# A change to a kernel

A Trainium2 kernel in raw Bass. Each change is traced through the code before it is run; then its result is given, and at the end why.

## The inputs

From the reference program:

~~~python
D_MODEL = 1024
BATCH = 1
SEQ = 256
DEPTH = 2
N_MIXERS = 3
N_HEADS = 8
HEAD_DIM = D_MODEL // N_HEADS
ROT_DIM = HEAD_DIM // 4
ROPE_THETA = 500000.0
MOBA_BLOCK = 256
MOBA_TOPK = 3
Q_CHUNK = 16
POOL_WINDOWS = (2, 4, 8, 16)
N_POOL_GROUPS = len(POOL_WINDOWS)
POOL_GROUP_DIM = D_MODEL // N_POOL_GROUPS
CONV_WIDTH = 3
D_FF = 4 * D_MODEL
NORM_EPS = 1e-6
NEG_INF = -1e30
DEPTH_2 = 1
N_MEM = 256
SSD_EXPAND = 2
D_INNER = SSD_EXPAND * D_MODEL
SSD_HEAD_DIM = 64
SSD_HEADS = D_INNER // SSD_HEAD_DIM
SSD_GROUPS = 4
SSD_STATE = 128
CONV_WIDTH_2 = 4
SSD_CHUNK = 128
XBC_DIM = D_INNER + 2 * SSD_GROUPS * SSD_STATE
MLA_HEADS = 16
QK_NOPE_DIM = 64
QK_ROPE_DIM = 32
QK_HEAD_DIM = QK_NOPE_DIM + QK_ROPE_DIM
V_HEAD_DIM = 64
Q_LORA_RANK = 384
KV_LORA_RANK = 256
ROPE_THETA_2 = 10000.0
Q_BLOCK = 128
XA_HEADS = 4
XA_HEAD_DIM = D_MODEL // XA_HEADS
N_EXPERT_GROUPS = 4
EXPERTS_PER_GROUP = 8
N_EXPERTS = N_EXPERT_GROUPS * EXPERTS_PER_GROUP
TOP_K = 2
D_EXPERT = 256
def setup_inputs(seed=0):
    out = dict(first_inputs(seed))
    for name, value in second_inputs(seed + 1).items():
        if name != "x":
            out[name + "_2"] = value
    return out
def setup_inputs(seed=0):
    import zlib
    import numpy as np
    out = dict(_drawn_inputs(seed))
    spreads = {}
    factors = {'conv_b_2': 2.972,
     'ssd_norm_2': 3.568,
     'q_a_norm_2': 5.51,
     'kv_a_norm_2': 8.0,
     'norm_xattn_2': 8.0,
     'norm_mem_2': 8.0,
     'norm_moe_2': 3.189,
     'b_router_group_2': 6.037,
     'b_router_expert_2': 7.08,
     'norm_final_2': 2.809}
    for name, (base, spread) in spreads.items():
        noise = np.random.default_rng([zlib.crc32(name.encode()), seed]).standard_normal(out[name].shape)
        drawn = base * np.exp(spread * noise) if base else spread * noise
        out[name] = jnp.asarray(drawn.astype(out[name].dtype))
    for name, factor in factors.items():
        out[name] = (out[name] * factor).astype(out[name].dtype)
    return out
~~~

## The kernel

This version passes the check below. Parts that the changes do not touch are left out, as marked.

~~~python
import math
from contextlib import ExitStack
import numpy as np
import concourse.bass as bass
from concourse import mybir
F32 = mybir.dt.float32
F32R = mybir.dt.float32r
BF16 = mybir.dt.bfloat16
I32 = mybir.dt.int32
ALU = mybir.AluOpType
ACT = mybir.ActivationFunctionType
AX_X = mybir.AxisListType.X
P = 128
TOK = 256
TB = TOK // P
D = 1024
KT = D // P
EPS = 1e-6
# ... lines 19 to 35 left out
NE = EG * EPG
# ... lines 37 to 42 left out
O_GM = O_GS + D
# ... lines 44 to 49 left out
ROWS = P // 2
# ... lines 51 to 55 left out
LAST_START = 2 * TOK - ROWS
# ... lines 57 to 186 left out
def plan():
# ... lines 188 to 263 left out
    c.fill_each("nat", 4, (0, 1, 2, 3))
    c.fill(4, "logits", 0)
    c.fill(5, "rank", 0)
    return c
def build_two_blocks(nc, a, out):
    c = plan()
    W, FILL, SPLIT = c.loads, c.fills, c.split
    with ExitStack() as ctx:
# ... lines 272 to 287 left out
        with nc.sbuf_tensor("expert_rows", [P, 2 * KT * TOK], F32) as x_plain:
# ... lines 289 to 311 left out
        eps_col = sb("eps_col", [P, 3])
# ... lines 313 to 323 left out
        psum = ctx.enter_context(nc.psum_tensor("psum", [P, 8, 512], F32))
        ytab = nc.dram_tensor("result_rows", (2 * TOK, D), F32, kind="Internal").ap()
# ... lines 326 to 354 left out
        v1 = at(A_V1, TB, D)
# ... lines 356 to 371 left out
        vh = at(A_VH, TB, D)
        xq, xk, xv = at(A_XQ, KT, TOK), at(A_XK, KT, TOK), at(A_XV, TB, D)
        sgate = at(A_SG, 2, 512)
        sq_late = at(A_LATE, KT, TOK)
        xin = at(A_OUT, TB, D)
        mem_in = at(A_MIN, TB, D)
        gain_ones = at(A_GAINS, KT, P)
        GU, DN = KT * 2 * DE, 2 * D
        ring_slots = [moe_raw[:, GU * i:GU * (i + 1)] for i in range(3)] + [results[:, 4 * D:8 * D]]
# ... lines 381 to 410 left out
        squares_out = results[:, 0:2 * D].rearrange("p (i t) -> p i t", i=2 * TB)
# ... lines 412 to 414 left out
        cols_by_place = results[:, 0:4 * D].rearrange("p (k j) -> p k j", k=KT)
        xe = x_plain[:, 0:2 * D].rearrange("p (b e k t) -> p b e k t", b=2, e=2, k=KT)
# ... lines 417 to 419 left out
        y_back = results[:, 0:4 * D].rearrange("p (c b d) -> p c b d", c=2, b=TB)
        y_sum = results[:, 4 * D:6 * D].rearrange("p (b d) -> p b d", b=TB)
        final_row = moe_raw[:, 0:D]
        before = cb_sb[:, 0:P]
        before_bits, ones_bits = (cb_sb[:, P + 64 * i:P + 64 * (i + 1)].bitcast(BF16) for i in range(2))
        mask_bits = kpe[:, 192:224].bitcast(BF16).rearrange("p (b e) -> p b e", b=TB)
        full = [sem(f"full{b}") for b in range(8)]
        made = [sem(f"made{b}") for b in range(8)]
        w_in = [sem(f"w_in{s}") for s in range(SLOTS)]
        s = {n: sem(n) for n in (
# ... lines 430 to 436 stand in the diff
            "gate_silu", "z_high", "z_low", "srec_ready", "p_second", "dt_ready", "conv_done", "xw_ready", "cs_ready", "ea_ready", "dec_ready",
            "m_ready", "y_ready", "z_tanh", "ssd_roots", "key_in", "kpe_copied", "kpe_roped", "rope_raw", "roped", "tables_moved", "hi_ready",
            "lo_ready", "units_done", "hid_high", "o_high", "both_ready", "latent_high", "latent_low",
            "folded", "fold_step", "acum_high", "acum_low", "row_ready", "x_summed", "root_first",
            "conv_first", "col_ready", "y_scaled", "xt_ready", "xh_ready", "out_stored", "rt_sub",
            "rt_exp", "dt_u", "dt_e", "angle", "sines")}
# ... lines 443 to 446 left out
        def bank(b):
            return psum[:, b, :]
# ... lines 449 to 488 left out
        for name, n in (("logits", EG + NE), ("gmax", 1), ("gs", EG), ("geq", EG), ("gcand", EG), ("gm", 1),
                        ("goh", EG), ("pick", NE), ("ein", EPG), ("v1", 1), ("eq1", EPG), ("cand", EPG), ("m", 1),
                        ("oh1", EPG), ("rest", EPG), ("v2", 1), ("ds", 1), ("eq2", EPG), ("oh2", EPG), ("ge", EG),
                        ("de", 1), ("gsum", 1), ("gw", 1), ("dsum", 1), ("w1", 1), ("w2", 1), ("mask", NE),
# ... lines 493 to 496 left out
        rope_flat = rope_b[:].rearrange("p b t -> p (b t)")
        final_rstd = rope_b[:, 1, :]
        chosen = rope_flat[:, 0:4 * NE].rearrange("p (c b e) -> p c b e", c=2, b=TB)
        placed = rope_flat[:, 4 * NE:8 * NE].rearrange("p (c b e) -> p c b e", c=2, b=TB)
        over, over_sum, upto, start_e = (rope_flat[:, (8 + i) * NE:(9 + i) * NE] for i in range(4))
        per_expert, before_e = rope_flat[:, 12 * NE:13 * NE], rope_flat[:, 13 * NE:14 * NE]
        place = rope_flat[:, 15 * NE + 4:15 * NE + 8]
        window_at, end_row = kpe[:, 0:SLOTS_ALL], kpe[:, SLOTS_ALL:2 * SLOTS_ALL]
        first_more, more_no, more_any, more_tmp8 = (kpe[:, 80 + 2 * MORE * i:80 + 2 * MORE * (i + 1)] for i in range(4))
        row_at, inside, not_past = (kpe[:, 112 + NB * i:112 + NB * (i + 1)] for i in range(3))
        row_in = kpe[:, 172:173]
# ... lines 508 to 513 stand in the diff
        def half_views(n, half):
            key, kind = SPLIT[n]
            slot = W[key][0]
            stage, j = key
            if kind == "k":
                src = ring[:, slot, half * UNIT:(half + 1) * UNIT].rearrange("p (k c) -> p k c", k=4)
            else:
                down = stage[:3] == "mlp" and (j == 2 * FC - 1 or (j and j % 2 == 0))
                kt, width = (2, D) if down or stage in ("kvb", "sout") else (3, 4 * QK) if stage == "qb" else (KT, TOK)
# ... lines 523 to 548 left out
        def _(sp):
            def rows_of(w, n):
                return w.rearrange("(k p) n -> p k n", p=P)[:, :, n]
            def wait_free(freed):
# ... lines 553 to 556 left out
                else:
                    b, _, n, _ = FILL[freed]
# ... lines 559 to 628 left out
            for j in range(2):
                load("kvb", j, rows_of(a["w_kv_b_2"][0], slice(j * D, (j + 1) * D)), D)
            so = a["w_ssd_out_2"][0].rearrange("(c k p) n -> c p k n", p=P, k=2)
            for j in range(8):
                load("sout", j, so[j], D)
# ... lines 634 to 637 left out
            b, _, n_o, _ = FILL["O", H1 + MH + XH - 1]
# ... lines 639 to 664 left out
            sp.dma_start(final_row, a["norm_final_2"].rearrange("(o d) -> o d", o=1).to_broadcast([P, D])).then_inc(
# ... lines 666 to 673 left out
        def _(pe):
            def open_bank(*key):
                b, n, _, _ = FILL[key]
# ... lines 677 to 679 left out
            def wait_made(*key):
                b, n, _, _ = FILL[key]
# ... lines 682 to 780 left out
            def mlp(i):
                stage = f"mlp{i}"
                u, first = FILL[stage, "first"]
# ... lines 784 to 866 left out
            def wo1_part(j, ks):
                b = open_bank("wo1", j) if ks[0] == 0 else FILL["wo1", j][0]
# ... lines 869 to 890 left out
            sums_bank = FILL["norm", 2][0]
# ... lines 892 to 1062 left out
            for part in range(4):
# ... lines 1064 to 1066 left out
                for tb in range(TB):
                    t = slice(tb * P, (tb + 1) * P)
                    key = ("vh", part // 2 * 2 + tb)
                    b = FILL[key][0] if part % 2 else open_bank(*key)
# ... lines 1071 to 1150 left out
            attention(CROSSED, scores3, values3, CROSS, meanwhile3)
            def turn_x(j):
                wait_made("xo", j)
                for k in (2 * j, 2 * j + 1):
                    for tb in range(TB):
                        key = ("nat", 2 * tb + j // 2)
                        b = open_bank(*key) if k % 4 == 0 else FILL[key][0]
# ... lines 1158 to 1163 stand in the diff
                for k in (2 * j, 2 * j + 1):
                    for tb in range(TB):
                        mm = pe.matmul(bank(b)[:, tb * (EG + NE):(tb + 1) * (EG + NE)],
                                       sq[:, k, tb * P:(tb + 1) * P], router_w[:, k, :],
                                       start=(k == 0 and tb == 0), stop=(k == KT - 1), skip_group_check=True)
                if j == KT // 2 - 1:
                    mm.then_inc(full[b], 1)
# ... lines 1171 to 1179 left out
            def warm(count):
                for _ in range(count):
                    pe.matmul(bank(7), zeros[:, 0:P], zeros[:], start=True, stop=True)
            warm(28)
            b = open_bank("rank", 0)
# ... lines 1185 to 1187 left out
            first_twice = mask_bits[:, 0:1, :].to_broadcast([P, 2, NE])
            pe.matmul(bank(b)[:, 0:2 * NE], before_bits, masks, start=True, stop=False, skip_group_check=True)
            pe.matmul(bank(b)[:, NE:3 * NE].rearrange("p (o e) -> p o e", o=2), ones_bits, first_twice, start=False,
                      stop=False, skip_group_check=True)
            pe.matmul(bank(b)[:, 2 * NE:3 * NE], ones_bits, mask_bits[:, 1, :], start=False, stop=True,
                      skip_group_check=True).then_inc(full[b], 1)
            def sorted_part(k, tb, half, start, stop):
# ... lines 1195 to 1225 stand in the diff
                        slot_landed(pe, "gate_up", n, e)
                for k in range(4 * part, 4 * part + 4):
                    for e in range(2):
                        mm = pe.matmul(bank2(buf)[ROWS * e:ROWS * (e + 1)], xe[:, buf, e, k, :],
                                       gate_up_of(n, e)[:, :, k * DE:(k + 1) * DE], start=(k == 0), stop=(k == KT - 1),
                                       skip_group_check=True)
# ... lines 1232 to 1240 left out
            def down(n):
# ... lines 1242 to 1246 left out
                for half in range(2):
                    y = bank(4 + 2 * (n % 2) + half)
                    for k in range(2):
                        for e in range(2):
                            rows = slice(ROWS * e, ROWS * (e + 1))
                            mm = pe.matmul(y[rows, :], acts[:, n % 2, k, rows],
                                           down_of(n, e)[:, k * D + half * 512:k * D + (half + 1) * 512],
# ... lines 1254 to 1265 left out
        def _(act):
            def wait_full(*key):
                b, _, n, by_units = FILL[key]
                act.wait_ge(s["units_done"] if by_units else full[b], n)
                return b
            def wait_made(*key):
                b, n, _, _ = FILL[key]
                act.wait_ge(made[b], n)
            fed = [0]
            def high_half(n, half, it=0, body=0):
# ... lines 1276 to 1283 left out
                for src, high, _ in half_pieces(n, half):
                    ins = act.activation(high, src, ACT.Copy)
# ... lines 1286 to 1290 left out
            def copy_out(dst, *key, view=None):
                b = wait_full(*key)
                act.activation(dst, view(b) if view else bank2(b), ACT.Copy).then_inc(made[b], 1)
            def norm_parts(n, k0=0, k1=KT):
                place = PLACE.get(n, sq)
                for k in range(k0, k1):
# ... lines 1297 to 1300 left out
                    act.activation(PARTS.get(n, (xh, xl))[0][:, k, :], place[:, k, :], ACT.Copy,
                                   scale=0.5 if n == "merged" else 1.0).then_inc(s["xh_ready"], 1)
            def column_scaled(dst, *key):
                b = wait_full(*key)
                for tb in range(TB):
                    ins = act.activation(dst[:, tb, :], bank2(b)[:, tb, :], ACT.Copy, scale=std_col[:, 1, tb:tb + 1])
                ins.then_inc(made[b], 1)
            def direct_parts(n, k0, k1):
                for k in range(k0, k1):
                    if k % 2 == 0:
                        wait_made(NORM[n][5], k // 2)
                    act.activation(PARTS.get(n, (xh, xl))[0][:, k, :], x[:, k, :], ACT.Copy,
                                   scale=gain_of(n, k)).then_inc(s["xh_ready"], 1)
            def late_square(j):
                act.activation(sq_late[:, 2 * j:2 * j + 2, :], x[:, 2 * j:2 * j + 2, :],
                               ACT.Square).then_inc(s["sq_ready"], 1)
# ... lines 1317 to 1319 left out
            def squares(n, only=None):
                src, _, _, _, _, after = NORM[n]
                for j, (k0, k1) in enumerate(PIECES[n]):
# ... lines 1323 to 1326 left out
                    elif n == 6:
                        wait_made("small", 0)
                        wait_made("small", 1)
                    elif n == 7:
# ... lines 1331 to 1334 left out
                    act.activation(sq[:, first + k0:first + k1, :], src[:, k0:k1, :],
                                   ACT.Square).then_inc(s["sq_ready"], 1)
            def root(n):
# ... lines 1338 to 1340 left out
                act.activation(std[:, 0, :], bank(b)[:, 0:TOK], ACT.Sqrt, bias=eps_col[:, 0:1],
# ... lines 1342 to 1351 left out
            def attention(at, segments, high, meanwhile=None):
                prob, probT = PROB[at], PROB_T[at]
                for i in range(at.heads + at.o_lag):
                    if i < at.heads:
                        n = at.first + i
                        act.wait_ge(s["att_max"], 2 * (n + 1))
                        for e, (c0, c1) in enumerate(segments):
                            act.activation(prob[:, i % at.bufs, c0:c1], prob[:, i % at.bufs, c0:c1], ACT.Exp,
                                           bias=smax[:, n % 3, e:e + 1],
                                           accum_out=ssum[:, n % 3, e:e + 1]).then_inc(s["exp_done"], 1)
# ... lines 1362 to 1367 left out
                    if at.shared and i < at.heads:
                        n, (c0, c1) = at.first + i, segments[1]
                        act.wait_ge(s["srec_ready"], i + 1)
                        act.activation(prob[:, i % at.bufs, c0:c1], prob[:, i % at.bufs, c0:c1], ACT.Copy,
# ... lines 1372 to 1375 left out
                    if n >= 0 and n % at.pair == at.pair - 1:
                        b = wait_full("O", at.lead(n))
                        dst, src = high(n // at.pair, b)
                        act.activation(dst, src, ACT.Copy).then_inc(s["o_high"], 1)
# ... lines 1380 to 1382 left out
            act.activation(std_col[:, 0, 0:1], eps_col[:, 0:1], ACT.Copy)
# ... lines 1384 to 1393 left out
            def input_high(k0, k1):
                for k in range(k0, k1):
                    b = wait_full("xT", k // 2)
                    act.activation(xh[:, k, :], bank2(b)[:, k % 2, :], ACT.Copy,
# ... lines 1398 to 1403 left out
            for tb in range(TB):
                act.activation(sq_late[:, 4 * tb:4 * tb + 4, :], xin[:, tb, :].rearrange("p (k t) -> p k t", k=4),
                               ACT.Square, accum_out=ssum[:, 0, tb:tb + 1]).then_inc(s["x_summed"], 1)
            feed(2)
            act.wait_ge(s["x_summed"], TB)
            act.activation(std_col[:, 0, :], ssum[:, 0, :], ACT.Sqrt, bias=eps_col[:, 0:1],
                           scale=1.0 / D).then_inc(s["root_first"], 1)
            feed(1)
            def rope1_back(p):
                act.wait_ge(s["roped"], p + 1)
                for q in range(2):
                    j = 2 * p + q
                    act.activation(qk[0:ROT, 2 * j:2 * j + 2, :], rope_raw[q * ROT:(q + 1) * ROT, p % 2],
                                   ACT.Copy).then_inc(s["rope_done"], 1)
            for j in range(8):
# ... lines 1419 to 1423 left out
                act.activation(rope_raw[q * ROT:(q + 1) * ROT, j // 2 % 2], qk[0:ROT, 2 * j:2 * j + 2, :],
                               ACT.Copy).then_inc(s["rope_raw"], 1)
                if j < 7:
                    feed(1)
                if j == 1:
# ... lines 1429 to 1431 left out
                    act.activation(std_col[:, 0, 0:1], eps_col[:, 0:1], ACT.Exp)
# ... lines 1433 to 1453 left out
            def mlp_hidden(i):
                u, first = FILL[f"mlp{i}", "first"]
                def step(it, n, last=False):
# ... lines 1457 to 1464 left out
                    act.activation(hid_h[:, b, :], sgate[:, b, :], ACT.Copy).then_inc(s["hid_high"], 1)
# ... lines 1466 to 1472 left out
                if i:
                    act.activation(gain_ones[:, :, 0:64], consts[:, C_ONE:C_ONE + 64].rearrange(
                        "p (o t) -> p o t", o=1).to_broadcast([P, KT, 64]), ACT.Copy)
                    for k in range(KT):
                        ins = act.activation(gain_ones[:, k, 64:P], consts[:, C_ONE:C_ONE + 64], ACT.Square,
# ... lines 1478 to 1480 left out
                    act.activation(gain_ones[:, :, 64:P], gain_ones[:, :, 64:P], ACT.Relu,
                                   bias=eps_col[:, 0:1]).then_inc(s["gains_set"], 1)
# ... lines 1483 to 1493 left out
            act.activation(std_col[:, 0, :], bank(b)[:, 0:TB], ACT.Sqrt, bias=eps_col[:, 0:1],
                           scale=1.0 / D).then_inc(made[b], 1)
# ... lines 1496 to 1503 left out
            for j in range(KT // 2):
                direct_parts("raw", 2 * j, 2 * j + 2)
                act.activation(sq[:, 2 * j:2 * j + 2, :], x[:, 2 * j:2 * j + 2, :], ACT.Square).then_inc(s["sq_ready"], 1)
            feed(2)
            b = wait_full("norm", 4)
            for r in (slice(0, 64), slice(64, P)):
                ins = act.activation(std[r, 2, :], bank(b)[64:P, 0:TOK], ACT.Sqrt, bias=eps_col[r, 1:2], scale=1.0 / D)
            ins.then_inc(s["both_ready"], 1)
            for r in (slice(0, 64), slice(64, P)):
                ins = act.activation(final_rstd[r, :], bank(b)[0:64, 0:TOK], ACT.Sqrt, bias=eps_col[r, 0:1], scale=1.0 / D)
# ... lines 1514 to 1517 left out
            for table in (sin_t, cos_t):
                act.activation(table[0:64, :], table[64:P, :], ACT.Copy).then_inc(s["tables_moved"], 1)
# ... lines 1520 to 1535 left out
            for j in range(12):
# ... lines 1537 to 1544 left out
                if j == 5:
                    act.wait_ge(s["xn_ready"], XN_NO[6])
                    for n in (6, 7):
                        b = wait_full("norm", n)
                        act.activation(std[:, n - 5, :], bank(b)[:, 0:TOK], ACT.Sqrt, bias=eps_col[:, 0:1],
                                       scale=1.0 / (NORM[n][1] * P)).then_inc(made[b], 1)
                if j == 8:
# ... lines 1552 to 1554 left out
                    for i in range(2):
                        act.activation(unit_pair[SH * i:SH * (i + 1), :],
                                       consts[SH * i:SH * (i + 1), C_ID + SH * i:C_ID + SH * (i + 1)], ACT.Copy)
                    act.activation(acum_parts[0:SH, :], dta[:, 1, :], ACT.Copy).then_inc(s["acum_high"], 1)
            conv_silu(11)
            copy_out(dtn[:], "dtT", 0, view=lambda b: bank(b)[:, 0:5 * SH].rearrange("p (a h) -> p a h", a=5))
            act.activation(std_col[:, 0, 0:1], eps_col[:, 0:1], ACT.Exp)
# ... lines 1562 to 1568 left out
            for g in range(NG):
# ... lines 1570 to 1605 left out
                if g == NG - 1:
                    act.activation(xh[:, 0:3, :], qa, ACT.Copy).then_inc(s["latent_high"], 1)
                    act.activation(xh[:, 3:5, :], ckv, ACT.Copy).then_inc(s["latent_high"], 1)
# ... lines 1609 to 1612 left out
            for j in range(4):
# ... lines 1614 to 1616 left out
                act.activation(heads_of(qh, j)[:, :, 0, :], bank2(b)[0:NOPE], ACT.Copy)
                act.activation(heads_of(qh, j)[:, :, 1, :], bank2(b)[NOPE:P], ACT.Copy).then_inc(made[b], 1)
# ... lines 1619 to 1621 left out
            def ssd_roots():
                wait_made("norm", 12)
                act.activation(std[:], std[:], ACT.Sqrt, bias=eps_col[:, 2:3],
                               scale=1.0 / (4 * P)).then_inc(s["ssd_roots"], 1)
                b = wait_full("norm", 13)
                act.activation(cb_sb[:], bank(b)[:, 0:TOK], ACT.Sqrt, bias=eps_col[:, 2:3],
                               scale=1.0 / (4 * P)).then_inc(made[b], 1)
                act.activation(std_col[:, 0, 1:2], eps_col[:, 0:1], ACT.Exp)
            def z_high(j):
# ... lines 1631 to 1633 left out
                act.activation(hid_h[:, j % 2, :].rearrange("p (k t) -> p k t", k=2), zs[:, 2 * j:2 * j + 2, :],
                               ACT.Copy).then_inc(s["z_high"], 1)
            for part in range(4):
                if part % 2 == 0:
                    b = wait_full("kh", part)
                    act.activation(heads_of(kh, part)[:, :, 0, :], bank2(b)[0:NOPE], ACT.Copy)
                    act.activation(heads_of(kh, part)[:, :, 1, :], bank2(b)[NOPE:P], ACT.Copy).then_inc(made[b], 1)
# ... lines 1641 to 1680 left out
                feed(2)
            def meanwhile3(i):
                if i < 3:
                    queries(i + 1)
                if i < 2 or i == 3:
                    values_of(min(i + 1, 3))
            values_of(0)
# ... lines 1688 to 1702 stand in the diff
            act.wait_ge(s["scaled_x"], 4)
            for tb in range(TB):
                wait_full("nat", 2 * tb)
                wait_full("nat", 2 * tb + 1)
                act.activation(x_nat[:, tb, :], psum[:, 2 * tb:2 * tb + 2, :].rearrange("p b t -> p (b t)"),
                               ACT.Copy).then_inc(s["nat_copied"], 1)
            act.wait_ge(s["rstd_ready"], 1)
            for tb in range(TB):
                act.wait_ge(s["nat_copied"], tb + 1)
                act.activation(nat_parts[:, 0, tb, :], x_nat[:, tb, :], ACT.Copy,
                               scale=rstd[:, tb:tb + 1]).then_inc(s["nat_high"], 1)
            act.activation(std_col[:, 0, 0:1], eps_col[:, 0:1], ACT.Exp)
# ... lines 1715 to 1717 left out
            def window_first(n, at=None):
                if n >= 2:
                    act.wait_ge(s["gates_full"], n - 1)
                at = first_column(n) if at is None else at
                act.activation(xe[:, n % 2, 0], cols_by_place[:, :, bass.ds(at, ROWS)],
                               ACT.Copy).then_inc(s["window_first"], 1)
# ... lines 1724 to 1727 left out
                act.activation(silu_out[n % 2][:], bank(n % 2)[:, 0:DE], ACT.Silu).then_inc(s["silu_done"], 1)
            def copy_y(n):
                act.wait_ge(s["y_full"], 2 * n + 1)
                if n >= 2:
                    act.wait_ge(y_stored[n % 2], 16 * (n // 2))
                act.activation(y_rows[:, n % 2, 0:512], bank(4 + 2 * (n % 2)), ACT.Copy).then_inc(s["y_first"], 1)
            for k in range(0, KT, 2):
# ... lines 1735 to 1747 stand in the diff
            act.activation(rt("de"), rt("ds"), ACT.Exp).then_inc(s["rt_exp"], 1)
            act.activation(roots[:, 3:4], eps_col[:, 0:1], ACT.Silu)
            for n in range(1, NB + 1):
                silu(n - 1)
                if n + 1 < NB:
                    if ORDER[n + 1] == PAIRS:
                        act.wait_ge(s["windows_ready"], 2)
                    window_first(n + 1)
# ... lines 1756 to 1758 left out
            act.activation(roots[:, 0:1], eps_col[:, 0:1], ACT.Sqrt)
            for tb in range(TB):
                for half in range(2):
                    part = slice(half * 512, (half + 1) * 512)
                    act.wait_ge(s["y_scaled"], 8 + 3 * tb + 2 + half)
                    act.activation(y_back[:, 0, tb, part], y_sum[:, tb, part], ACT.Square,
                                   accum_out=sums[:, 2 * half + tb:2 * half + tb + 1]).then_inc(s["final_sums"], 1)
                act.wait_ge(s["half_mean"], 2 + tb)
                act.wait_ge(s["final_sums"], 2 * tb + 2)
                act.activation(roots[:, 2 + tb:3 + tb], sums[:, 2 + tb:3 + tb], ACT.Sqrt, bias=half_mean[:, tb:tb + 1],
                               scale=1.0 / D).then_inc(s["final_root"], 1)
        @block.vector
        def _(dve):
            steps = [0]
            def link(ins):
                steps[0] += 1
                ins.then_inc(s["dve_step"], 1)
                dve.wait_ge(s["dve_step"], steps[0])
            def wait_full(*key):
                b, _, n, by_units = FILL[key]
                dve.wait_ge(s["units_done"] if by_units else full[b], n)
                return b
            def wait_made(*key):
                b, n, _, _ = FILL[key]
# ... lines 1783 to 1918 left out
            dve.memset(eps_col[:, 0:1], EPS)
            dve.memset(eps_col[:, 1:2], EPS * EPS)
            link(dve.memset(eps_col[:, 2:3], 4 * EPS))
# ... lines 1922 to 1928 left out
            def input_low(k0, k1):
                for k in range(k0, k1):
                    dve.wait_ge(s["xh_ready"], k - k % 2 + 2)
                    x_turned = bank2(FILL["xT", k // 2][0])[:, k % 2, :]
# ... lines 1933 to 2004 left out
            def mlp_square(i):
                u, first = FILL[f"mlp{i}", "first"]
# ... lines 2007 to 2038 left out
                def add_scaled(j):
                    dve.wait_ge(s["y_scaled"], 4 * i + j + 1)
                    pair = x[:, 2 * j:2 * j + 2, :]
                    dve.tensor_tensor(pair, pair, scaled[j % 2], ALU.add).then_inc(made[FILL[f"mlp{i}y", j][0]], 1)
# ... lines 2043 to 2155 left out
            def z_silu(j):
                dve.wait_ge(s["z_tanh"], j + 1)
                b = FILL["z", j][0]
# ... lines 2159 to 2319 left out
            dve.wait_ge(s["before_ready"], 1)
            dve.memset(ones_bits, 1.0)
            dve.tensor_tensor(before_bits, before, ident, ALU.subtract).then_inc(s["before_ready"], 1)
            for j in range(4):
                add_to_x("xo", j)
                wait_made("xo", j)
                for k in (2 * j, 2 * j + 1):
# ... lines 2327 to 2334 stand in the diff
            def nat_low(tb):
                dve.wait_ge(s["nat_high"], tb + 1)
                dve.scalar_tensor_tensor(nat_parts[:, 1, tb, :], x_nat[:, tb, :], rstd[:, tb:tb + 1],
                                         nat_parts[:, 0, tb, :].bitcast(F32), ALU.mult,
                                         ALU.subtract).then_inc(s["nat_low"], 1)
            def first_of(eq, n, iota, cand, m, onehot):
                link(dve.scalar_tensor_tensor(cand, eq, -float(n), iota, ALU.mult, ALU.add))
# ... lines 2342 to 2346 left out
            lg = rt("logits")
# ... lines 2348 to 2354 left out
            link(dve.tensor_reduce(rt("gmax"), glog, AX_X, ALU.max))
            link(dve.tensor_tensor(rt("geq"), glog, spread(rt("gmax"), EG), ALU.is_equal))
            first_of(rt("geq"), EG, iota[:, :, 0:EG], rt("gcand"), rt("gm"), rt("goh"))
            pick = rt("pick").rearrange("p b (g e) -> p b g e", g=EG)
            goh4 = rt("goh").rearrange("p b (g o) -> p b g o", o=1).to_broadcast([P, TB, EG, EPG])
            link(dve.tensor_tensor(pick, lg[:, :, EG:].rearrange("p b (g e) -> p b g e", g=EG), goh4, ALU.mult))
            link(dve.tensor_reduce(rt("ein"), pick.rearrange("p b g e -> p b e g"), AX_X, ALU.add))
            link(dve.tensor_reduce(rt("v1"), rt("ein"), AX_X, ALU.max))
            link(dve.tensor_tensor(rt("eq1"), rt("ein"), spread(rt("v1"), EPG), ALU.is_equal))
            first_of(rt("eq1"), EPG, iota, rt("cand"), rt("m"), rt("oh1"))
            link(dve.scalar_tensor_tensor(rt("rest"), rt("oh1"), NEG, rt("ein"), ALU.mult, ALU.add))
            link(dve.tensor_reduce(rt("v2"), rt("rest"), AX_X, ALU.max))
            link(dve.tensor_tensor(rt("eq2"), rt("rest"), spread(rt("v2"), EPG), ALU.is_equal))
            first_of(rt("eq2"), EPG, iota, rt("cand"), rt("m"), rt("oh2"))
            for choice in range(2):
                eight = rt(f"oh{choice + 1}").rearrange("p b (o e) -> p b o e", o=1).to_broadcast([P, TB, EG, EPG])
# ... lines 2371 to 2377 stand in the diff
            numbers = consts[:, C_IOTA:C_IOTA + NE]
            def same(t, *shape):
                return t.rearrange("p (o e) -> p o e", o=1).to_broadcast([P, shape[0], NE])
# ... lines 2381 to 2387 stand in the diff
            link(dve.tensor_reduce(place.rearrange("p (c b) -> p c b", c=2), placed, AX_X, ALU.add))
            dve.wait_ge(s["gain_in"], 32)
            for tb in range(TB):
                dve.tensor_scalar(sort[:, tb, :], iota_row, place[:, tb:tb + 1], None, ALU.is_equal).then_inc(s["sort_ready"], 1)
# ... lines 2392 to 2397 stand in the diff
            dve.tensor_tensor(rt("gs"), glog, spread(rt("gmax"), EG), ALU.subtract).then_inc(s["rt_sub"], 1)
            dve.tensor_tensor(rt("ds"), rt("v2"), rt("v1"), ALU.subtract).then_inc(s["rt_sub"], 1)
            def first_column(n):
                slot = 2 * ORDER[n] + 1
                return dve.value_load(window_ids[0:1, slot:slot + 1], min_val=0, max_val=LAST_START)
            def window_second(n, at=None):
                if n >= 2:
                    dve.wait_ge(s["gates_full"], n - 1)
                at = first_column(n) if at is None else at
                dve.tensor_copy(xe[:, n % 2, 1], cols_by_place[:, :, bass.ds(at, ROWS)]).then_inc(s["window_second"], 1)
            for k in range(1, KT, 2):
# ... lines 2409 to 2421 stand in the diff
            def rows_inside(first, blocks):
                half = [slice(ROWS * e, ROWS * (e + 1)) for e in range(2)]
                slots = slice(2 * blocks.start, 2 * blocks.stop)
                for r, at in zip(half, by_halves(window_at[:, slots])):
                    ins = dve.tensor_scalar(row_at[r, blocks], at, row_in[r, :], None, ALU.add)
                link(ins)
                for r, begin in zip(half, by_halves(first)):
                    dve.tensor_tensor(inside[r, blocks], row_at[r, blocks], begin, ALU.is_ge)
                for r, end in zip(half, by_halves(end_row[:, slots])):
                    ins = dve.tensor_tensor(not_past[r, blocks], end, row_at[r, blocks], ALU.is_gt)
# ... lines 2432 to 2435 left out
                dve.tensor_tensor(slot_rows[:, blocks], inside[:, blocks], row_at[:, blocks],
                                  ALU.add).then_inc(s["ids_ready"], 1)
            def first_rows():
                dve.tensor_copy(row_in[0:ROWS, :], consts[0:ROWS, C_ROW:C_ROW + 1])
                dve.tensor_scalar(row_in[ROWS:P, :], consts[ROWS:P, C_ROW:C_ROW + 1], -float(ROWS), None, ALU.add)
                link(dve.scalar_tensor_tensor(end_row[:, 0:NE], start_e, float(ROWS), upto, ALU.add, ALU.min))
                rows_inside(start_e, slice(0, PAIRS))
            def places():
                dve.tensor_copy(place_ids[:], place).then_inc(s["places_ready"], 1)
            def mixing_weights():
                dve.wait_ge(s["rt_exp"], 2)
                link(dve.tensor_reduce(rt("gsum"), rt("ge"), AX_X, ALU.add))
                link(dve.reciprocal(rt("gw"), rt("gsum")))
                link(dve.tensor_scalar(rt("dsum"), rt("de"), 1.0, None, ALU.add))
                link(dve.reciprocal(rt("w1"), rt("dsum")))
                link(dve.tensor_tensor(rt("w2"), rt("de"), rt("w1"), ALU.mult))
                link(dve.tensor_tensor(rt("w1"), rt("w1"), rt("gw"), ALU.mult))
                link(dve.tensor_tensor(rt("w2"), rt("w2"), rt("gw"), ALU.mult))
            def more_blocks(part):
# ... lines 2455 to 2457 left out
                if part == 0:
                    link(dve.tensor_tensor(per_expert, upto, start_e, ALU.subtract))
                    link(dve.tensor_scalar(over, per_expert, ROWS + 0.5, None, ALU.is_gt))
                    link(dve.scalar_tensor_tensor(over, per_expert, 2 * ROWS + 0.5, over, ALU.is_gt, ALU.add))
                    link(dve.scalar_tensor_tensor(over, per_expert, 3 * ROWS + 0.5, over, ALU.is_gt, ALU.add))
                    link(dve.tensor_tensor_scan(over_sum, ones[:, 0:NE], over, 0.0, ALU.mult, ALU.add))
                    link(dve.tensor_tensor(before_e, over_sum, over, ALU.subtract))
                if part == 1:
                    dve.tensor_tensor(sel, same(over_sum, 2 * MORE), each, ALU.is_gt)
# ... lines 2467 to 2469 left out
                    link(dve.scalar_tensor_tensor(before_e, before_e, -float(ROWS), start_e, ALU.mult, ALU.add))
# ... lines 2471 to 2474 left out
                if part == 3:
                    link(dve.tensor_scalar(more_no, more_no, float(P), float(NOWHERE), ALU.mult, ALU.add))
                    link(dve.scalar_tensor_tensor(more_no, more_any, -float(NOWHERE), more_no, ALU.mult, ALU.add))
                    dve.tensor_scalar(more_rows[:], more_no, consts[:, C_ROW:C_ROW + 1], None,
                                      ALU.add).then_inc(s["more_ready"], 1)
                if part == 4:
                    link(dve.tensor_scalar(more_tmp8, count8, float(ROWS), float(ROWS), ALU.mult, ALU.add))
                    link(dve.tensor_tensor(more_tmp8, more_tmp8, more_any, ALU.mult))
                    link(dve.tensor_tensor(first_more, first_more, more_tmp8, ALU.add))
                    link(dve.scalar_tensor_tensor(end_row[:, NE:], first_more, float(ROWS), end_row[:, NE:], ALU.add, ALU.min))
                    link(dve.tensor_scalar(window_at[:, NE:], first_more, float(LAST_START), None, ALU.min))
                    dve.tensor_copy(window_ids[0:1, NE:], window_at[0:1, NE:]).then_inc(s["windows_ready"], 1)
# ... lines 2487 to 2508 left out
            for n in range(1, NB + 1):
# ... lines 2510 to 2512 left out
                if n + 1 < NB:
                    if ORDER[n + 1] == PAIRS:
                        dve.wait_ge(s["windows_ready"], 2)
                    window_second(n + 1)
# ... lines 2517 to 2525 left out
            def half_mean_of(tb):
                dve.wait_ge(s["final_sums"], 2 * tb + 1)
                dve.tensor_scalar(half_mean[:, tb:tb + 1], sums[:, tb:tb + 1], 1.0 / D, EPS, ALU.mult,
                                  ALU.add).then_inc(s["half_mean"], 1)
            for tb in range(TB):
                dve.wait_ge(s[f"back_in{tb}0"], 16)
                dve.scalar_tensor_tensor(y_sum[:, tb, :], y_back[:, 0, tb, :], rt("w1")[:, tb, :], x_nat[:, tb, :],
# ... lines 2533 to 2535 left out
                for half in range(2):
                    part = slice(half * 512, (half + 1) * 512)
                    dve.scalar_tensor_tensor(y_sum[:, tb, part], y_back[:, 1, tb, part], rt("w2")[:, tb, :],
                                             y_sum[:, tb, part], ALU.mult, ALU.add).then_inc(s["y_scaled"], 1)
                half_mean_of(tb)
            for tb in range(TB):
                dve.wait_ge(s["final_root"], tb + 1)
                link(dve.reciprocal(rstd[:, 2 + tb:3 + tb], roots[:, 2 + tb:3 + tb]))
# ... lines 2544 to 2548 left out
        def _(pool):
            def wait_full(*key):
                b, _, n, _ = FILL[key]
                pool.wait_ge(full[b], n)
            def wait_made(*key):
                b, n, _, _ = FILL[key]
# ... lines 2555 to 2578 left out
            blank = zeros[:].bitcast(F32).rearrange("p (j n) -> p j n", j=1).to_broadcast([P, D // TOK, TOK])
# ... lines 2580 to 2585 left out
            def gather():
                pool.wait_ge(s["places_ready"], 1)
                for tb in range(TB):
                    for choice in range(2):
                        i = choice * TB + tb
                        pool.indirect_dma_start(y_back[:, choice, tb, :], None, ytab,
                                                bass.IndirectOffsetOnAxis(place_ids[:, i:i + 1], 0),
                                                bounds_check=2 * TOK - 1, oob_is_err=False).then_inc(s[f"back_in{tb}{choice}"], 16)
            pool.wait_ge(s["ids_ready"], 1)
            pool.wait_ge(s["cleared"], 64)
            def fetch(n, e, names, dst, landed):
                j = ORDER[n] - PAIRS
                row = bass.IndirectOffsetOnAxis(more_rows[:, 2 * j + e:2 * j + e + 1], 0)
# ... lines 2599 to 2612 left out
            for n in range(NB):
                pool.wait_ge(s["y_first"], n + 1)
                pool.wait_ge(s["y_second"], n + 1)
                if n == extra[0]:
                    pool.wait_ge(s["ids_ready"], 2)
                i = ORDER[n]
                pool.indirect_dma_start(ytab, bass.IndirectOffsetOnAxis(slot_rows[:, i:i + 1], 0), y_rows[:, n % 2, :], None,
# ... lines 2620 to 2622 left out
                if n + 4 in extra:
                    if n + 4 == extra[0]:
                        pool.wait_ge(s["more_ready"], 1)
# ... lines 2626 to 2635 left out
def kernel(**inputs):
# ... lines 2637 to 2646 left out
    out = nc.dram_tensor("out", (1, TOK, D), _mybir.dt.float32, kind="ExternalOutput").ap()
    build_two_blocks(nc, args, out)
    return _run(nc, [arrays], core_ids=[0]).results[0]["out"]
~~~

## The check

Each version is built for the chip and then run in the instruction-level simulator with its race detector on. The run must end, and the outputs must be finite and agree with the reference within bounds. A version can fail by a data race, a semaphore race, a deadlock, NaN or inf, wrong values, a read of memory that it has not written, or a refusal by the build. The simulator fills memory that was never written with NaN and refuses most reads of bytes that still belong to an earlier tile.

## Change 1, to the kernel above

~~~diff
--- before.py
+++ after.py
@@ -430,7 +430,7 @@
             "const_in", "const_rest", "first_rows_in", "more_rows_in", "x_in", "mem_in", "band_in", "pos_in", "par_in", "router_in", "zeros_set",
             "gain_in", "final_in", "back_in00", "back_in01", "back_in10", "back_in11", "gates_full", "y_full", "scaled_x", "x_squared", "half_mean", "root_done",
             "rstd_ready", "masks_ready", "cleared", "nat_high", "nat_low", "sort_ready", "sorted_full", "sorted_even",
-            "sorted_odd", "windows_ready", "window_first", "window_second", "ids_ready", "places_ready", "more_ready",
+            "sorted_odd", "windows_ready", "window_first", "window_second", "early_first", "early_second", "nat_begun", "ids_ready", "places_ready", "more_ready",
             "silu_done", "act_done", "act_full", "act_copied", "y_first", "y_second", "final_sums", "final_root",
             "final_ready", "before_ready", "nat_copied",
             "sq_ready", "xn_ready", "dve_step", "att_max", "exp_done", "p_ready", "rope_done", "gains_set", "gated_folded", "queries_roped", "queries_moved0", "queries_moved1", "hid_ready",
@@ -508,6 +508,7 @@
         is_late, late_no = kpe[:, 180:184], kpe[:, 184:192]
         more_tmp = arena_rest[:, 0:2 * MORE * NE].rearrange("p (i e) -> p i e", i=2 * MORE)
         half_mean = rope_flat[:, 15 * NE + 20:15 * NE + 22]
+        third_sums = rope_flat[:, 15 * NE + 22:15 * NE + 24]
         sums, roots, rstd = (rope_flat[:, 15 * NE + 8 + 4 * i:15 * NE + 12 + 4 * i] for i in range(3))
         def rt(name):
             return RT[name]
@@ -1158,6 +1159,8 @@
                         mm = pe.transpose(bank(b)[:, (k % 4) * P:(k % 4 + 1) * P], x[:, k, tb * P:(tb + 1) * P], ident)
                         if k % 4 == 3:
                             mm.then_inc(full[b], 1)
+                        elif k == 5:
+                            mm.then_inc(s["nat_begun"], 1)
             def add_logits(j):
                 b = open_bank("logits", 0)
                 pe.wait_ge(s["scaled_x"], j + 1)
@@ -1195,31 +1198,36 @@
                 part = nat_parts[:, half, tb, :].rearrange("p (q k) -> p k q", k=KT)[:, k, :]
                 return pe.matmul(bank((4 + k) % 8), part, sort[:, tb, :], start=start, stop=stop, skip_group_check=True)
             warm(16)
-            pe.wait_ge(s["nat_low"], 1)
+            pe.wait_ge(s["nat_high"], TB)
             pe.wait_ge(s["sort_ready"], TB)
             for k in range(4):
                 sorted_part(k, 0, 0, True, False)
-                sorted_part(k, 0, 1, False, False)
-            pe.wait_ge(s["nat_high"], TB)
             pe.wait_ge(s["sort_ready"], 2 * TB)
             for k in range(4):
                 sorted_part(k, 1, 0, False, False)
-            pe.wait_ge(s["nat_low"], TB)
-            for k in range(4):
-                sorted_part(k, 1, 1, False, True).then_inc(s["sorted_full"], 1)
             for k in range(4, KT):
+                sorted_part(k, 0, 0, True, False)
+            for tb in range(TB):
+                pe.wait_ge(s["nat_low"], tb + 1)
+                for k in range(4):
+                    mm = sorted_part(k, tb, 1, False, tb == TB - 1)
+                    if tb == TB - 1:
+                        mm.then_inc(s["sorted_full"], 1)
+            for k in range(4, KT):
+                sorted_part(k, 1, 0, False, False)
                 for tb in range(TB):
-                    for half in range(2):
-                        mm = sorted_part(k, tb, half, tb == 0 and half == 0, tb == TB - 1 and half == 1)
+                    mm = sorted_part(k, tb, 1, False, tb == TB - 1)
                 mm.then_inc(s["sorted_full"], 1)
-            pe.wait_ge(s["sorted_even"], 2)
-            pe.wait_ge(s["sorted_odd"], 2)
-            warm(8)
             def gate_up(n, part):
                 buf = n % 2
-                if part == 0:
+                if n == 0 and part == 0:
+                    pe.wait_ge(s["sorted_even"], 3)
+                    pe.wait_ge(s["early_first"], 1)
+                    pe.wait_ge(s["early_second"], 1)
+                elif n == 0 or part == 0:
                     pe.wait_ge(s["window_first"], n + 1)
                     pe.wait_ge(s["window_second"], n + 1)
+                if part == 0:
                     if n >= 2:
                         pe.wait_ge(s["act_done"], n - 1)
                     for e in range(2):
@@ -1688,15 +1696,22 @@
             queries(0)
             attention(CROSSED, CROSS, two_tiles, meanwhile3)
             feed(6)
-            for half in range(2):
-                for tb in range(TB):
-                    b = wait_full("nat", 2 * tb + half)
-                    act.activation(squares_out[:, 2 * half + tb, :], bank(b), ACT.Square,
-                                   accum_out=sums[:, 2 * half + tb:2 * half + tb + 1]).then_inc(s["x_squared"], 1)
-                if half == 0:
-                    act.activation(roots[:, 2:3], eps_col[:, 0:1], ACT.Sqrt)
+            for tb in range(TB):
+                b = wait_full("nat", 2 * tb)
+                act.activation(squares_out[:, tb, :], bank(b), ACT.Square,
+                               accum_out=sums[:, tb:tb + 1]).then_inc(s["x_squared"], 1)
+            act.activation(roots[:, 2:3], eps_col[:, 0:1], ACT.Sqrt)
+            for tb in range(TB):
+                act.wait_ge(s["nat_begun"], tb + 1)
+                b = FILL["nat", 2 * tb + 1][0]
+                act.activation(squares_out[:, TB + tb, 0:TOK], bank(b)[:, 0:TOK], ACT.Square,
+                               accum_out=third_sums[:, tb:tb + 1]).then_inc(s["x_squared"], 1)
+            for tb in range(TB):
+                b = wait_full("nat", 2 * tb + 1)
+                act.activation(squares_out[:, TB + tb, TOK:], bank(b)[:, TOK:], ACT.Square,
+                               accum_out=sums[:, TB + tb:TB + tb + 1]).then_inc(s["x_squared"], 1)
             act.wait_ge(s["half_mean"], 1)
-            act.wait_ge(s["x_squared"], 2 * TB)
+            act.wait_ge(s["x_squared"], 3 * TB)
             for tb in range(TB):
                 act.activation(roots[:, tb:tb + 1], sums[:, TB + tb:TB + tb + 1], ACT.Sqrt, bias=half_mean[:, tb:tb + 1],
                                scale=1.0 / D).then_inc(s["root_done"], 1)
@@ -1735,13 +1750,18 @@
                 if k == 4:
                     act.wait_ge(s["windows_ready"], 1)
                     columns = [first_column(n) for n in range(2)]
+                    act.wait_ge(s["sorted_even"], 2)
+                    act.wait_ge(s["sorted_odd"], 2)
+                    act.activation(xe[:, 0, 0, 0:4], cols_by_place[:, 0:4, bass.ds(columns[0], ROWS)],
+                                   ACT.Copy).then_inc(s["early_first"], 1)
                 act.wait_ge(s["sorted_full"], k + 1)
                 act.activation(cols_by_place[:, k, :], bank((4 + k) % 8), ACT.Copy,
                                scale=gain_pk[:, k:k + 1]).then_inc(s["sorted_even"], 1)
             act.wait_ge(s["sorted_even"], KT // 2)
             act.wait_ge(s["sorted_odd"], KT // 2)
-            for n in range(2):
-                window_first(n, columns[n])
+            act.activation(xe[:, 0, 0, 4:], cols_by_place[:, 4:, bass.ds(columns[0], ROWS)],
+                           ACT.Copy).then_inc(s["window_first"], 1)
+            window_first(1, columns[1])
             act.wait_ge(s["rt_sub"], 1)
             act.activation(rt("ge"), rt("gs"), ACT.Exp).then_inc(s["rt_exp"], 1)
             act.wait_ge(s["rt_sub"], 2)
@@ -2327,8 +2347,9 @@
                     ins = dve.tensor_scalar(sq[:, k, :], x[:, k, :], col("norm_moe_2", k), None, ALU.mult)
                 ins.then_inc(s["scaled_x"], 1)
                 feed(2 if j < 3 else 0)
-            dve.wait_ge(s["x_squared"], TB)
-            dve.tensor_scalar(half_mean, sums[:, 0:TB], 1.0 / D, EPS, ALU.mult, ALU.add).then_inc(s["half_mean"], 1)
+            dve.wait_ge(s["x_squared"], 2 * TB)
+            link(dve.tensor_tensor(half_mean, sums[:, 0:TB], third_sums, ALU.add))
+            dve.tensor_scalar(half_mean, half_mean, 1.0 / D, EPS, ALU.mult, ALU.add).then_inc(s["half_mean"], 1)
             dve.wait_ge(s["root_done"], TB)
             dve.reciprocal(rstd[:, 0:TB], roots[:, 0:TB]).then_inc(s["rstd_ready"], 1)
             dve.wait_ge(s["rstd_ready"], 1)
@@ -2371,7 +2392,6 @@
                 ins = dve.tensor_tensor(chosen[:, choice].rearrange("p b (g e) -> p b g e", g=EG), goh4, eight, ALU.mult)
             link(ins)
             dve.tensor_tensor(mask_bits, chosen[:, 0], chosen[:, 1], ALU.add).then_inc(s["masks_ready"], 1)
-            nat_low(0)
             b = wait_full("rank", 0)
             rank = bank(b)[:, 0:TB * NE].rearrange("p (b e) -> p b e", b=TB)
             count = bank(b)[:, TB * NE:(TB + 1) * NE]
@@ -2381,7 +2401,6 @@
             link(dve.tensor_tensor_scan(upto, ones[:, 0:NE], count, 0.0, ALU.mult, ALU.add))
             link(dve.tensor_tensor(start_e, upto, count, ALU.subtract))
             link(dve.tensor_tensor(rt("late"), rank, same(start_e, TB), ALU.add))
-            dve.tensor_scalar(rt("mask"), rank, ROWS - 0.5, None, ALU.is_gt)
             for choice in range(2):
                 ins = dve.tensor_tensor(placed[:, choice], chosen[:, choice], rt("late"), ALU.mult)
             link(ins)
@@ -2392,6 +2411,7 @@
                 dve.wait_ge(s["sort_ready"], 2 * tb + 1)
                 dve.scalar_tensor_tensor(sort[:, tb, :], iota_row, place[:, TB + tb:TB + tb + 1], sort[:, tb, :].bitcast(F32),
                                          ALU.is_equal, ALU.add).then_inc(s["sort_ready"], 1)
+            nat_low(0)
             nat_low(1)
             link(dve.tensor_scalar(window_at[:, 0:NE], start_e, float(LAST_START), None, ALU.min))
             dve.tensor_copy(window_ids[0:1, 0:NE], window_at[0:1, 0:NE]).then_inc(s["windows_ready"], 1)
@@ -2409,13 +2429,17 @@
                 if k == 5:
                     dve.wait_ge(s["windows_ready"], 1)
                     columns = [first_column(n) for n in range(2)]
+                    dve.wait_ge(s["sorted_odd"], 2)
+                    dve.wait_ge(s["sorted_even"], 2)
+                    dve.tensor_copy(xe[:, 0, 1, 0:4], cols_by_place[:, 0:4, bass.ds(columns[0], ROWS)]).then_inc(
+                        s["early_second"], 1)
                 dve.wait_ge(s["sorted_full"], k + 1)
                 dve.tensor_scalar(cols_by_place[:, k, :], bank((4 + k) % 8), gain_pk[:, k:k + 1], None,
                                   ALU.mult).then_inc(s["sorted_odd"], 1)
             dve.wait_ge(s["sorted_odd"], KT // 2)
             dve.wait_ge(s["sorted_even"], KT // 2)
-            for n in range(2):
-                window_second(n, columns[n])
+            dve.tensor_copy(xe[:, 0, 1, 4:], cols_by_place[:, 4:, bass.ds(columns[0], ROWS)]).then_inc(s["window_second"], 1)
+            window_second(1, columns[1])
             def by_halves(t):
                 t = t.rearrange("p (n e) -> p e n", e=2)
                 return [t[ROWS * e:ROWS * (e + 1), e, :] for e in range(2)]
~~~

### Trace

1. The diff, in order.
 - Semaphores `early_first`, `early_second`, `nat_begun` are added.
 - `third_sums` is a new view of `rope_flat`, 2 columns.
 - `turn_x`: the transpose at k == 5 increments `nat_begun`.
 - PE sorting: matmuls over banks (4+k)%8 are reordered. `warm(8)` and two waits are removed. `gate_up(0, 0)` waits on `sorted_even` 3 and the early semaphores; `gate_up(0, 1)` waits on the windows.
 - ACT squares: the second-half nat banks are read in two pieces, columns 0:256 after `nat_begun` and 256:512 after full. `x_squared` ends at 6.
 - ACT and DVE: `xe[:, 0, e, 0:4]` is copied early, and `4:` later.
 - DVE: `half_mean` sums two parts, `nat_low(0)` moves, and the `rt("mask")` write goes.

2. Space for `third_sums`. NE = 32, so 15*NE = 480. `sums` is 488:492, `roots` 492:496, `rstd` 496:500, `half_mean` 500:502, `third_sums` 502:504. `rope_flat` has 512 columns, and `place` is 484:488. Its writer is the ACT `accum_out`, one column per tb. DVE reads after `x_squared` 4. ACT increments run nat 0 and nat 2 (1, 2), then the third quarters (3, 4), so both columns are written. `link` orders the add before the in-place scale.

3. Arithmetic. `sums[0:2]` holds 512 columns, `third_sums` the next 256, and `sums[2:4]` the last 256. The root adds `sums[TB+tb]/D` to `half_mean`, giving all 1024 columns and one EPS. Both root waits, `half_mean` 1 and `x_squared` 6, can be met.

4. Does `nat_begun` count rightly? At j = 2, k = 4 and then k = 5 run, each with tb 0 then 1. Only k = 5 increments, giving 1 for tb 0 and 2 for tb 1. Columns 0:256 of bank 2*tb+1 hold k = 4, 5. TensorE writes complete in program order, so the data read is complete.

5. What does PE do to that bank next? With `fill_each("nat", 4, (0, 1, 2, 3))`, key 2*tb+1 is bank 1 for tb 0 and bank 3 for tb 1; ACT's `psum[:, 2 * tb:2 * tb + 2, :]` agrees. `turn_x(3)` transposes k = 6, 7 into columns 256:512 of the same bank. For k = 6, k % 4 is 2, so the code takes `FILL[key][0]` with no `open_bank`. Its only printed wait is `wait_made("xo", 3)`.

6. Could that wait carry an order from ACT's early read? `made` for xo 3 comes from DVE's `add_to_x("xo", 3)`. In that loop DVE's printed wait is on `made` of xo, and `x_squared` is first waited on after the loop. ACT's early square signals only `x_squared`. Its earlier `feed(6)` comes before the square, so nothing there covers the read. The printed lines hold no edge from ACT's read of bank 1 or 3 to PE's write of k = 6, and `nat_begun` orders only k = 5 before the read.

7. Is disjoint columns enough? The Trainium skill's PSUM page says a TensorE write and a ScalarE read in the same bank and 32-partition quadrant at once raise a collision, even for disjoint columns. Both accesses cover all 128 partitions. The kernel's own `input_low` waits `k - k % 2 + 2`, holding DVE off a bank until ACT has finished both of its halves. Before the change, `wait_full("nat", 2 * tb + half)` kept ACT away until k = 7 was written. That protection is lost for the first half. PE may reach k = 6 while ACT is still squaring, since ACT may be late from `feed(6)` or the Sqrt table load. This is an unordered same-bank pair.

8. Sorting groups. Banks 4-7 get (tb 0, high, start), (tb 1, high), (tb 0, low), (tb 1, low, stop). Banks 0-3 get the same four products, with the start issued earlier. Each bank has one start and one group. `sort_ready` is 2 after tb 0's two writes and 4 after tb 1's, matching the waits.

9. Do starts in banks 0-3 hit live nat data? PE waited `nat_high` 2. ACT issues the second `nat_high` after `nat_copied` 2, so all four banks have been read. Bank 5 (rank) is read before the sort matrix is built, and the removed `mask` operation was another such reader. Whether `rt("mask")` is read later cannot be seen.

10. Moved `nat_low` calls. Both precede `windows_ready` and DVE's k = 1 wait. PE needs `nat_low` 1 and 2 only after its high products, and DVE does not need `sorted_full` before making them. ACT at k = 4 waits for `sorted_odd` 2, from DVE's k = 1, 3; DVE at k = 5 waits for `sorted_even` 2, from ACT's k = 0, 2. PE had signalled those four. No cycle appears.

11. `gate_up(0, 0)` writes bank 0, which held k = 4. `sorted_even` goes 1, 2, 3 for k = 0, 2, 4, so 3 means bank 0 has been read. It reads `xe` k 0:4, covered by both early semaphores. Part 1 waits for `window_first` and `window_second` 1, given after counts of 4 and 4. The removed waits for 2 and 2 are implied by `early_first`, so banks 4-7 are free before `down(0)`.

12. The early `xe` copies read `cols_by_place` k 0:4 while k >= 4 is written: disjoint slices. `xe` is `x_plain[:, 0:2 * D]`. PE still reads `nat_parts` for k = 4..7 at that time; the placement of `nat_parts` is left out, so nothing is claimed. Each `xe` slice is 4 × 64 columns on both sides, a legal shape for ACT and DVE.

13. Weighing: values, counts and the new expert start trace cleanly. The one open place is ACT's read of nat banks 1 and 3 against PE's k = 6, 7 transposes into them. It is missing an ordering edge on every schedule, though actual overlap depends on timing. The forecast is a PSUM bank conflict reported as a data race; the remaining doubt is whether the detector judges this pair by bank or by byte.

Verdict before the run: it fails with a data race (chance of passing: 36 in 100).

### Result

The version failed with a data race.

~~~text
PsumBankConflict: PSUM bank conflict (core 0): PE WRITE(psum) and the earlier Activation READ(psum) both use PSUM bank 1, partitions 0-31, and nothing orders them: the earlier instruction is Activation instruction #838 and engine PE is only synchronized with Activation instructions through #834.
Prior Instruction I-10203 : ACT Activation wait:S[nat_begun]>=1 out=[dt.float32@results_set+1024:[[8192, 128], [1, 256]], dt.float32@rope_b_set+502:[[512, 128], [1, 1]]] in=[dt.float32@psum_set+512:[[4096, 128], [1, 256]], 0, 1, 0] func=ActivationFunctionType.Square  update:S[x_squared]++1
Current Instruction I-7744 :  PE Matmult wait:S[made7]>=20 out=[dt.float32@psum_set+768:[[4096, 128], [1, 128]]] in=[dt.float32@consts_sb_set:[[802, 128], [1, 128]], dt.float32@xres_set+1536:[[2048, 128], [1, 128]]] start_tensor_calc=True stop_tensor_calc=True is_transpose=True tile_size=(128, 128) tile_position=(0, 0) 
~~~

## Trying a fix

Steps 5 to 7 found it: instruction I-10203, the Square of columns 0:256 in bank 1, and I-7744, the transpose for k = 6 at column 256. I-7744's wait, made7 >= 20, is `wait_made("xo", 3)`. Bank 3 has the same slip for tb 1.

~~~diff
--- before.py
+++ after.py
@@ -1157,4 +1157,6 @@
                         key = ("nat", 2 * tb + j // 2)
                         b = open_bank(*key) if k % 4 == 0 else FILL[key][0]
+                        if k == 6:
+                            pe.wait_ge(s["x_squared"], TB + tb + 1)
                         mm = pe.transpose(bank(b)[:, (k % 4) * P:(k % 4 + 1) * P], x[:, k, tb * P:(tb + 1) * P], ident)
                         if k % 4 == 3:
~~~

Counts 3 and 4 of `x_squared` come from the early squares of banks 1 and 3, so each bank is read before k = 6, and k = 7 follows. Those squares need only `nat_begun` and full banks 0 and 2, all signalled earlier on PE. A cycle through the left-out `feed(6)` is unlikely. The larger risk is a hidden second fault: the early `xe` copies may overlap `nat_parts`, whose placement is left out. Chance of passing: 66 in 100.

The patched version passed the check.

The pass confirms that the two waits close the reported pair, and it met no deadlock through the left-out `feed`, which the forecast guessed at; the patched version was not run on a chip. The patch cures the fault: each k = 6 transpose waits for the early square of its own bank. It gives up the overlap of each early square with the k = 6 and 7 transposes into its own bank; the square of bank 3 may still overlap the k = 6 transpose into bank 1. The feared clash of `xe` with `nat_parts` did not show.

## Why change 1 failed

The rule that decides the case is on the Trainium skill's PSUM page: a TensorE write and a ScalarE read of one bank and quadrant must be ordered, even at disjoint columns. Before the change, `wait_full("nat", 2 * tb + half)` kept ACT out of the bank until k = 7 was written.

A chip can be harmed: by that page, if the two overlap, `PSUM_COLLISION` is raised and the reader mostly gets wrong data. Whether they overlap here was not run.

The trace in hindsight. The forecast of the trace was right, and steps 6 and 7 decided it. Step 6 rested partly on the hidden bodies of `feed` and `add_to_x`, and the message settles that doubt. It also settles step 13's doubt: the checker judges by bank. Step 5 took the bank numbers from `fill_each` without its body; the message confirms bank 1, and ACT's `psum[:, 2 * tb:2 * tb + 2, :]` supports bank 3.

One clause of step 10 is false: PE issues the tb 1 high products of k = 4 to 7 after its waits for `nat_low` 1 and 2, so not all high products come first. DVE's `nat_low` work still waits for none of them, so that step's finding of no cycle is untouched.

Step 12 left the placement of `nat_parts` open. The patched version keeps the early `xe` copies and the reordered sorting and passes, so the check found no unordered overlap there, though the placement itself is still not printed.

To carry over. When a change lets ScalarE read part of a PSUM bank before TensorE has finished filling it, look for an edge from that read to TensorE's next write in the same bank and quadrant; disjoint columns do not replace it. The same holds for any two of TensorE, ScalarE and VectorE in one bank and quadrant.
